# A change to a kernel

A Trainium2 kernel in raw Bass. Each change is traced through the code before it is run; then its result is given, and at the end why.

## The inputs

From the reference program:

~~~python
D_MODEL = 1024
BATCH = 1
SEQ = 512
DEPTH = 1
DEC_BATCH = 1
DEC_SEQ = 256
PAST_LEN = 128
GRID_W = 64
EPS = 1e-6
POOL_WIDTH = D_MODEL // 2
POOL_WINDOWS = (2, 4, 8, 16)
POOL_GROUPS = len(POOL_WINDOWS)
POOL_GROUP_DIM = POOL_WIDTH // POOL_GROUPS
HEAD_DIM = 64
N_Q_HEADS = 8
N_KV_HEADS = 2
GQA_GROUP = N_Q_HEADS // N_KV_HEADS
ATTN_WIDTH = N_Q_HEADS * HEAD_DIM
KV_WIDTH = N_KV_HEADS * HEAD_DIM
MIX_WIDTH = POOL_WIDTH + ATTN_WIDTH
IN_WIDTH = POOL_WIDTH + ATTN_WIDTH + 2 * KV_WIDTH
ROPE_HALF = HEAD_DIM // 2
ROPE_THETA = 10000.0
ATTN_SCALE = 1.0 / math.sqrt(HEAD_DIM)
Q_BLOCK = 128
PEER_HEADS = 8
PEER_NKEYS = 128
PEER_EXPERTS = PEER_NKEYS * PEER_NKEYS
PEER_KEY_DIM = 256
PEER_HALF = PEER_KEY_DIM // 2
PEER_TOPK = 16
PEER_CHUNK = 128
kernel_name = "hymba_pool_gqa_peer_encoder"
_drawn_inputs = setup_inputs
def setup_inputs(seed: int = 0) -> dict:
    key = jax.random.key(seed)
    ks = jax.random.split(key, 15)
    f32 = jnp.float32
    nrm = lambda k, shape, s: jax.random.normal(k, shape, f32) * s
    return {
        "x_prompt": nrm(ks[0], (BATCH, SEQ, D_MODEL), 1.0),
        "x_sample": nrm(ks[1], (DEC_BATCH, DEC_SEQ, D_MODEL), 1.0),
        "norm1_g": 1.0 + nrm(ks[2], (DEPTH, D_MODEL), 0.02),
        "w_in": nrm(ks[3], (DEPTH, D_MODEL, IN_WIDTH), D_MODEL ** -0.5),
        "pool_w": nrm(ks[4], (DEPTH, POOL_GROUPS, POOL_GROUP_DIM, POOL_GROUP_DIM), POOL_GROUP_DIM ** -0.5),
        "pool_scale": 1.0 + nrm(ks[5], (DEPTH, POOL_WIDTH), 0.02),
        "q_norm_g": 1.0 + nrm(ks[6], (DEPTH, HEAD_DIM), 0.02),
        "k_norm_g": 1.0 + nrm(ks[7], (DEPTH, HEAD_DIM), 0.02),
        "w_out": nrm(ks[8], (DEPTH, MIX_WIDTH, D_MODEL), MIX_WIDTH ** -0.5),
        "norm2_g": 1.0 + nrm(ks[9], (DEPTH, D_MODEL), 0.02),
        "peer_wq": nrm(ks[10], (DEPTH, D_MODEL, PEER_HEADS * PEER_KEY_DIM), D_MODEL ** -0.5),
        "peer_subkeys": nrm(ks[11], (DEPTH, PEER_HEADS, 2, PEER_NKEYS, PEER_HALF), PEER_HALF ** -0.5),
        "peer_u": nrm(ks[12], (DEPTH, PEER_EXPERTS, D_MODEL), D_MODEL ** -0.5),
        "peer_v": nrm(ks[13], (DEPTH, PEER_EXPERTS, D_MODEL), PEER_HEADS ** -0.5),
    }
def setup_inputs(seed=0):
    import zlib
    import numpy as np
    out = dict(_drawn_inputs(seed))
    spreads = {}
    factors = {'norm1_g': 2.779, 'pool_scale': 8.216, 'q_norm_g': 8.0, 'k_norm_g': 8.0, 'norm2_g': 21.362}
    for name, (base, spread) in spreads.items():
        noise = np.random.default_rng([zlib.crc32(name.encode()), seed]).standard_normal(out[name].shape)
        drawn = base * np.exp(spread * noise) if base else spread * noise
        out[name] = __import__('jax').numpy.asarray(drawn.astype(out[name].dtype))
    for name, factor in factors.items():
        out[name] = (out[name] * factor).astype(out[name].dtype)
    return out
~~~

## The kernel

This version passes the check below. Parts that the changes do not touch are left out, as marked.

~~~python
import numpy as np
from contextlib import ExitStack
import concourse.bass as bass
from concourse import mybir
P = 128
D = 1024
KD = D // P
SEQ_TILES = ((0, 4), (4, 2))
TT = 6
TOK = TT * P
HALF = TOK // 2
WC = 256
# ... lines 13 to 17 left out
NK = 128
TOPK = 16
EPS = 1e-6
LOWEST = -3.4028234663852886e38
GRID_W, ROPE_HALF, ROPE_THETA = 64, 32, 10000.0
WINDOWS = (2, 4, 8, 16)
UNITS_T = 8
PAIR = 2
# ... lines 26 to 31 stand in the diff
    def did(self, instruction):
        instruction.then_inc(self.sem, 1)
        self.n += 1
        return self.n
    def settle(self):
        self.eng.wait_ge(self.sem, self.n)
    def step(self, instruction):
        self.did(instruction)
        self.settle()
    def rewind(self):
        self.settle()
        self.eng.sem_inc(self.sem, -self.n)
        self.n = 0
def build(nc, io):
    F32, F32R, U32 = mybir.dt.float32, mybir.dt.float32r, mybir.dt.uint32
    ALU, ACT, AX = mybir.AluOpType, mybir.ActivationFunctionType, mybir.AxisListType
    ds = bass.ds
    ctx = ExitStack()
    with ctx:
        def sb(name, words, dt=F32):
            return ctx.enter_context(nc.sbuf_tensor(name, [P, words], dt))
        def sem(name):
            return ctx.enter_context(nc.semaphore(name))
        FTh_ = sb("feat_hi", KD * TOK, F32R)
        FTl_ = sb("feat_lo", KD * TOK, F32R)
        Wr_ = sb("w_raw", 2 * KD * WC)
        Wh_ = sb("w_hi", 2 * KD * WC, F32R)
        Wl_ = sb("w_lo", 2 * KD * WC, F32R)
        A_ = sb("arena_a", 17664)
        B_ = sb("arena_b", 5760)
        KV_ = sb("keys_values", 2 * TOK + 2 * TT * 192, F32R)
# ... lines 63 to 68 left out
        ps = ctx.enter_context(nc.psum_tensor("ps", [P, 8, 512], F32))
        def view(buf, at, *shape):
            n = int(np.prod(shape))
            v = buf[:, at:at + n]
            if len(shape) == 2:
                return v.rearrange("p (a b) -> p a b", a=shape[0])
            if len(shape) == 3:
                return v.rearrange("p (a b c) -> p a b c", a=shape[0], b=shape[1])
            if len(shape) == 4:
                return v.rearrange("p (a b c d) -> p a b c d", a=shape[0], b=shape[1], c=shape[2])
            return v
        FTh, FTl = view(FTh_, 0, KD, TOK), view(FTl_, 0, KD, TOK)
# ... lines 81 to 108 left out
        ur = view(Wr_, 2048, 2, KD, P)
        uh, ul = view(Wh_, 2048, 2, KD, P), view(Wl_, 2048, 2, KD, P)
        oh_g = Wh_[:, 0:2048].rearrange("p (a t c i) -> p a t c i", a=2, t=SG, c=2)
        oh_2 = view(Wl_, 0, 2, SG, P)
        oh_1 = view(Wr_, 0, 2, SG, P)
        Gst = view(A_, 0, 2, NK, BLK)
# ... lines 115 to 125 left out
        IDX = view(B_, 3328, 2, P)
        CE = view(B_, 3584, HEADS, TOPK)
        par = view(B_, 3712, 2, 4, P)
        G_ps = [ps[:, b:b + 2, :].rearrange("p b (m c i) -> p c (b m) i", m=2, c=2) for b in (4, 6)]
        si_u = iu[:, 0:32].rearrange("p (a b) -> p a b", a=2)
        ci_u = iu[:, 32:48]
# ... lines 132 to 141 stand in the diff
        small_in = sem("small_in")
        xt_in = [sem(f"xt_in{i}") for i in range(KD)]
        vec_in, xr_in, sk_in = sem("vec_in"), sem("xr_in"), sem("sk_in")
        x_in = [sem(f"x_in{t}") for t in range(TT)]
        w_in = [sem(f"w_in{i}") for i in range(2)]
        band_in = [sem(f"band_in{i}") for i in range(2)]
        ft_hi, ft_lo, w_hi, w_lo, w_used = (sem(n) for n in ("ft_hi", "ft_lo", "w_hi", "w_lo", "w_used"))
        sq1, var1, root1, rstd1_ok = (sem(n) for n in ("sq1", "var1", "root1", "rstd1_ok"))
        z_mm, z_ev = sem("z_mm"), sem("z_ev")
        var10, root10, zn_ok, rope_ok, rope_step = (sem(n) for n in ("var10", "root10", "zn_ok", "rope_ok", "rope_step"))
        pool_mm, pool_ev, mix_mm, mix_hi, mix_lo = (sem(n) for n in ("pool_mm", "pool_ev", "mix_mm", "mix_hi", "mix_lo"))
        qk_tr, k_hi, k_lo, q_ev, q_hi, q_lo, v_parts = (
            sem(n) for n in ("qk_tr", "k_hi", "k_lo", "q_ev", "q_hi", "q_lo", "v_parts"))
        qk_mm, max_ok, exp_ok, sum_inv, p_ok, p_tr, pt_hi, pt_lo, pv_mm, o_hi, o_lo = (
            sem(n) for n in ("qk_mm", "max_ok", "exp_ok", "sum_inv", "p_ok", "p_tr", "pt_hi", "pt_lo", "pv_mm", "o_hi",
                             "o_lo"))
        y_mm, y_ev = sem("y_mm"), sem("y_ev")
        sq2, var2, root2, rstd2_ok, xs_act, xs_dve, xn_tr, xn_hi, xn_lo = (
            sem(n) for n in ("sq2", "var2", "root2", "rstd2_ok", "xs_act", "xs_dve", "xn_tr", "xn_hi", "xn_lo"))
        y_out, y_in = sem("y_out"), sem("y_in")
        qp_mm, qp_ev, s_mm, s_ev = (sem(n) for n in ("qp_mm", "qp_ev", "s_mm", "s_ev"))
        s_out = [sem(f"s_out{i}") for i in range(2)]
        u_in = [sem(f"u_in{i}") for i in range(2)]
        u_hi, u_lo, h_mm, gelu_ok = (sem(n) for n in ("u_hi", "u_lo", "h_mm", "gelu_ok"))
        gel_out = [sem(f"gel_out{i}") for i in range(2)]
        s_load, s_read, oh2_ok, ohg_ok, g_mm, g_ev = (sem(n) for n in ("s_load", "s_read", "oh2_ok", "ohg_ok", "g_mm", "g_ev"))
        g_out = [sem(f"g_out{i}") for i in range(2)]
        ce_ok, ce_exp, gate_ok, par_tr = (sem(n) for n in ("ce_ok", "ce_exp", "gate_ok", "par_tr"))
        oh1_ok, g_part, par_ev = sem("oh1_ok"), sem("g_part"), sem("par_ev")
# ... lines 171 to 178 stand in the diff
        out_tiles = [io["y_prompt"][0, P * t:P * t + P, :] for t in range(4)] + \
                    [io["y_sample"][0, P * t:P * t + P, :] for t in range(2)]
        smalls = [(ident[:, :], io["ident"]), (iota[:, :], io["iota"]),
                  (poolw[:, :], io["pool_w"]), (gqk, io["gqk"].partition_broadcast(P)),
                  (B_[:, 5376:5760], io["rope"])]
        s_dram, gel_dram, g_dram, y_dram = io["s_dram"], io["gel_dram"], io["g_dram"], io["y_dram"]
# ... lines 185 to 188 left out
        def pe_split_product(out, lh, ll, rh, rl, first, last):
            nc.tensor.matmul(out, lh, rh, start=first, stop=False)
            nc.tensor.matmul(out, lh, rl, start=False, stop=False)
            return nc.tensor.matmul(out, ll, rh, start=False, stop=last)
        block = ctx.enter_context(nc.Block())
        @block.sync
        def _(sp):
            def load_xt(k):
                sp.dma_start(xst[:, k, :], io["xT"][:, k, :]).then_inc(xt_in[k], 16)
            def load_w(n, slot):
                sp.dma_start(Wr[:, slot, :, :], io["w_all"][ds(n, 1), :, :, :].squeeze(0)).then_inc(w_in[slot], 16)
            sp.dma_start(vecs[:, :], io["vecs"]).then_inc(vec_in, 16)
# ... lines 201 to 208 left out
            for gi in range(2):
                sp.dma_start(band[:, gi, :, :], io["band"][gi]).then_inc(band_in[gi], 16)
# ... lines 211 to 213 left out
            for gi in range(2, 4):
                sp.wait_ge(pool_mm, 2 * (gi - 1))
                sp.dma_start(band[:, gi % 2, :, :], io["band"][gi]).then_inc(band_in[gi % 2], 16)
# ... lines 217 to 221 left out
            sp.dma_start(skT, io["skT"]).then_inc(sk_in, 16)
# ... lines 223 to 225 left out
            def head_io(i, s, more):
# ... lines 227 to 231 left out
                sp.dma_start(s_dram[ds(h, 1), :, :, :].squeeze(0), s_sb[:, s, :, :]).then_inc(s_out[s], 16)
# ... lines 233 to 236 left out
            for s in range(2):
                sp.dma_start(ur[:, s, :, :], io["uT"][s]).then_inc(u_in[s], 16)
# ... lines 239 to 247 left out
            def unit(U, prefetch, more_scores, piece=None):
                for s in range(2):
# ... lines 250 to 256 left out
                    for half in range(2):
                        sp.dma_start(gel_dram[half][ds(U * 2 + s, 1), :, :].squeeze(0),
                                     gel[:, s, half * HALF:(half + 1) * HALF]).then_inc(gel_out[s], 16)
# ... lines 260 to 262 left out
            def store_g(Tb, hb, piece):
                sp.wait_ge(g_ev, Tb * 32 + (hb * 16 + 16 + 2))
                sp.dma_start(g_dram[ds(Tb * 2 + hb, 1), :, ds(piece * 32, 32), :].squeeze(0),
                             Gst[:, hb, ds(piece * 32, 32), :]).then_inc(g_out[hb], 16)
# ... lines 267 to 274 left out
            with sp.Fori(2, TT - 1) as T:
                for hb in range(2):
                    with sp.Fori(0, 4) as q:
                        unit(T * 8 + (q + 4 * hb), True, True, (T - 2 + hb, 1 - hb, q))
# ... lines 279 to 282 left out
            with sp.Fori(2, 4) as q:
                unit(q + 44, True, False, (4, 0, q))
            for hb in range(2):
                with sp.Fori(0, 4) as q:
                    unit(q + (48 + 4 * hb), True, False, (4 + hb, 1 - hb, q))
            with sp.Fori(0, 4) as q:
# ... lines 289 to 326 stand in the diff
        def _(act):
            act.sem_inc(exp_ok, 3)
            act.sem_inc(z_ev, 6)
            act.sem_inc(qp_ev, 4)
            act.sem_inc(gelu_ok, 4)
            for s in range(2):
                act.sem_inc(gel_out[s], 32)
                act.sem_inc(g_out[s], 16)
                act.sem_inc(s_out[s], 16)
            def w_split_hi(n):
# ... lines 337 to 339 left out
                nc.scalar.activation(Wh[:, n % 2, :, :], Wr[:, n % 2, :, :], ACT.Copy).then_inc(w_hi, 1)
            w_split_hi(0)
            act.wait_ge(vec_in, 16)
            for k in range(KD):
                act.wait_ge(xt_in[k], 16)
                nc.scalar.activation(FTh[:, k, :], xst[:, k, :], ACT.Copy, scale=g1[:, k:k + 1]).then_inc(ft_hi, 1)
# ... lines 346 to 367 left out
            def pooled_out(gi):
                for q, (t0, n) in enumerate(SEQ_TILES):
# ... lines 370 to 372 left out
                    nc.scalar.activation(pooled[:, gi % 2, t0 * P:(t0 + n) * P], ps[:, q, 0:n * P],
                                         ACT.Copy).then_inc(pool_ev, 1)
# ... lines 375 to 384 left out
            nc.scalar.activation(Vh2, z[:, :, V_COL:V_COL + P].rearrange("p t (a b) -> p t a b", a=2),
                                 ACT.Copy).then_inc(v_parts, 1)
            for r in range(5):
# ... lines 388 to 391 left out
                nc.scalar.activation(dst[:, 0:512], ps[:, b, :], ACT.Copy).then_inc(ok, 1)
                nc.scalar.activation(dst[:, 512:768], ps[:, b + 1, 0:256], ACT.Copy).then_inc(ok, 1)
            def pt_out(j, u):
# ... lines 395 to 398 left out
                nc.scalar.activation(PTh[:, u // 2 % 2, 0:n, (u % 2) * P:(u % 2 + 1) * P],
                                     ps[:, 3 + u % 3, 0:n * P].rearrange("p (a b) -> p a b", a=n),
                                     ACT.Copy).then_inc(pt_hi, 1)
# ... lines 402 to 442 left out
            for t in (0, 2, 4):
                nc.scalar.activation(xs[:, t, :], y[:, t, :], ACT.Copy, scale=rs2[:, t:t + 1]).then_inc(xs_act, 1)
            for i in range(16):
                half, k = i // 8, i % 8
# ... lines 447 to 450 left out
            def head(i, s, more):
                h = i * 2 + s
                for n in range(4):
# ... lines 454 to 456 left out
                    nc.scalar.activation(qpT[:, s, n % 2, (n // 2) * HALF:(n // 2 + 1) * HALF], ps[:, n, 0:HALF],
                                         ACT.Copy).then_inc(qp_ev, 1)
                if more:
                    act.wait_ge(w_in[(11 + s) % 2], i * 16 + 16 * ((11 + s) // 2 + 1))
                    act.wait_ge(w_used, h + 10)
                    nc.scalar.activation(Wh[:, (11 + s) % 2, :, :], Wr[:, (11 + s) % 2, :, :],
                                         ACT.Copy).then_inc(w_hi, 1)
# ... lines 464 to 468 left out
            for s in range(2):
                act.wait_ge(u_in[s], 16)
                nc.scalar.activation(uh[:, s, :, :], ur[:, s, :, :], ACT.Copy).then_inc(u_hi, 1)
            head(3, 1, False)
            def unit(U, Ub, prefetch, T=None):
                for s in range(2):
                    for half in range(2):
                        if half == 0:
                            act.wait_ge(gel_out[s], U * 32 + 32)
                        act.wait_ge(h_mm, U * 4 + (2 * s + half + 1))
                        nc.scalar.activation(gel[:, s, half * HALF:(half + 1) * HALF], ps[:, 2 * s + half, 0:HALF],
                                             ACT.Gelu).then_inc(gelu_ok, 1)
                        if half == 1 and prefetch:
                            act.wait_ge(u_in[s], U * 16 + 32)
                            nc.scalar.activation(uh[:, s, :, :], ur[:, s, :, :], ACT.Copy).then_inc(u_hi, 1)
                        if Ub is not None:
                            sg = 2 * s + half
                            act.wait_ge(g_mm, Ub * 4 + (sg + 3))
                            nc.scalar.activation(G_lo[:, sg % 2, :, :], G_ps[sg % 2][:, 1, :, :],
                                                 ACT.Copy).then_inc(g_part, 1)
                        if T is not None and s == half == 0:
# ... lines 490 to 495 left out
            with act.Fori(1, TT) as T:
                for hb in range(2):
                    act.wait_ge(g_out[hb], T * 64 - 48)
                    with act.Fori(0, 4 - hb) as q:
                        unit(T * 8 + (q + 4 * hb), T * 8 + (q + (4 * hb - 8)), True)
                unit(T * 8 + 7, T * 8 - 1, True, T)
            for hb in range(2):
                act.wait_ge(g_out[hb], TT * 64 - 48)
                with act.Fori(0, 4) as q:
# ... lines 505 to 531 stand in the diff
            for v in (Vh, Vl):
                nc.gpsimd.memset(v.bitcast(F32), 0.0).then_inc(zero_v, 1)
            steps = Steps(pool, rope_step)
            for t in range(TT):
                pool.wait_ge(zn_ok, t + 1)
                src = zn[:, t % 2, :].rearrange("p (g a i) -> p g a i", a=2, i=16)
                dst = qkr[:, t, :].rearrange("p (g a i) -> p g a i", a=2, i=16)
# ... lines 539 to 544 left out
                for first, second, op, o in ((c, s, ALU.subtract, 0), (s, c, ALU.add, 1)):
                    steps.did(nc.gpsimd.tensor_tensor(ta, part(src, 0), first, ALU.mult))
                    steps.step(nc.gpsimd.tensor_tensor(tb, part(src, 1), second, ALU.mult))
                    ins = nc.gpsimd.tensor_tensor(part(dst, o), ta, tb, op)
                    if o == 0:
                        steps.step(ins)
# ... lines 551 to 553 left out
            def scale(j):
                for u, (q, hh, t) in enumerate(units):
                    n = SEQ_TILES[q][1]
                    pool.wait_ge(sum_inv, j * NU + (u + 1))
                    nc.gpsimd.tensor_tensor(Pb[:, u % 4, 0:n * P], Pb[:, u % 4, 0:n * P],
                                            rrec[:, u:u + 1].to_broadcast([P, n * P]), ALU.mult).then_inc(p_ok, 1)
            with pool.Fori(0, 4) as j:
                scale(j)
            def gate_one_hots(Tb, h):
                for sg in range(4):
                    pool.wait_ge(oh1_ok, Tb * 32 + (h * 4 + sg + 1))
                    nc.gpsimd.tensor_tensor(
                        oh_g[:, sg % 2, :, :, :], oh_1[:, sg % 2, :, :].unsqueeze(2).to_broadcast([P, SG, 2, P]),
                        par[:, ds(Tb % 2, 1), 2:4, ds(h * 16 + sg * SG, SG)].squeeze(1).rearrange("p c t -> p t c")
                        .unsqueeze(3).to_broadcast([P, SG, 2, P]), ALU.mult).then_inc(ohg_ok, 1)
# ... lines 569 to 586 stand in the diff
            dve.sem_inc(pt_lo, 3)
            dve.sem_inc(y_ev, 6)
            dve.sem_inc(s_ev, 4)
# ... lines 590 to 595 stand in the diff
                dve.wait_ge(w_hi, n + 1)
                tt(Wl[:, n % 2, :, :], Wr[:, n % 2, :, :], Wh[:, n % 2, :, :].bitcast(F32),
                   ALU.subtract).then_inc(w_lo, 1)
            def newton(r, root, a, tmp, ok):
                dve.wait_ge(root, 1)
                steps.step(nc.vector.reciprocal(r, r))
                steps.step(tt(tmp[1], r, r, ALU.mult))
                steps.step(tt(tmp[1], tmp[1], a, ALU.mult))
                steps.step(ts(tmp[1], tmp[1], -0.5, 1.5, ALU.mult, ALU.add))
                return tt(r, r, tmp[1], ALU.mult)
            w_split_lo(0)
            for k in range(KD):
                dve.wait_ge(ft_hi, k + 1)
                nc.vector.scalar_tensor_tensor(FTl[:, k, :], xst[:, k, :], g1[:, k:k + 1],
                                               FTh[:, k, :].bitcast(F32), ALU.mult, ALU.subtract).then_inc(ft_lo, 1)
            w_split_lo(1)
            dve.wait_ge(sq1, TT)
            ts(tmp6, ss1, 1.0 / D, EPS, ALU.mult, ALU.add).then_inc(var1, 1)
# ... lines 614 to 617 left out
            for t in range(TT):
                dve.wait_ge(z_ev, 6 + 12 + t + 1)
                steps.step(tt(zn[:, 0, :], z[:, t, 0:QK], z[:, t, 0:QK], ALU.mult))
                steps.step(nc.vector.tensor_reduce(ss10[:, 10 * t:10 * t + 10],
                                                   zn[:, 0, :].rearrange("p (h d) -> p h d", d=64), AX.X, ALU.add))
            ts(tmp10, ss10, 1.0 / 64, EPS, ALU.mult, ALU.add).then_inc(var10, 1)
# ... lines 624 to 627 left out
            for t in range(TT):
# ... lines 629 to 633 left out
                tt(zn[:, t % 2, :], zn[:, t % 2, :], gqk, ALU.mult).then_inc(zn_ok, 1)
            w_split_lo(5)
            def mix_rest(gi):
                for q, (t0, n) in enumerate(SEQ_TILES):
                    dve.wait_ge(mix_hi, 2 * gi + q + 1)
                    nc.vector.scalar_tensor_tensor(
                        FTl[:, 4 + gi, t0 * P:(t0 + n) * P], ps[:, 2 + q, 0:n * P], pool_scale[:, gi:gi + 1],
                        FTh[:, 4 + gi, t0 * P:(t0 + n) * P].bitcast(F32), ALU.mult, ALU.subtract).then_inc(mix_lo, 1)
# ... lines 642 to 644 left out
            tt(Vl2, z[:, :, V_COL:V_COL + P].rearrange("p t (a b) -> p t a b", a=2), Vh2.bitcast(F32),
               ALU.subtract).then_inc(v_parts, 1)
            for b, c in ((0, 512), (1, 256)):
                dve.wait_ge(k_hi, b + 1)
                tt(kTl[:, b * 512:b * 512 + c], ps[:, 4 + b, 0:c], kTh[:, b * 512:b * 512 + c].bitcast(F32),
                   ALU.subtract).then_inc(k_lo, 1)
# ... lines 651 to 656 left out
            def pt_rest(j, u):
# ... lines 658 to 660 left out
                tt(PTl[:, g, 0:n, cols], ps[:, 3 + u % 3, 0:n * P].rearrange("p (a b) -> p a b", a=n),
                   PTh[:, g, 0:n, cols].bitcast(F32), ALU.subtract).then_inc(pt_lo, 1)
            def o_rest(j, q):
                t0, n = SEQ_TILES[q]
                dve.wait_ge(o_hi, j * 2 + (q + 1))
                tt(FTl[:, ds(j, 1), t0 * P:(t0 + n) * P].squeeze(1), ps[:, 6 + q, 0:n * P],
                   FTh[:, ds(j, 1), t0 * P:(t0 + n) * P].squeeze(1).bitcast(F32), ALU.subtract).then_inc(o_lo, 1)
            def pair(j, first=False):
                dve.wait_ge(q_hi, j + 1)
                tt(qTl, qT_all[:, ds(j, 1), :].squeeze(1), qTh.bitcast(F32), ALU.subtract).then_inc(q_lo, 1)
# ... lines 671 to 704 left out
            for i in range(16):
                half, k = i // 8, i % 8
# ... lines 707 to 737 left out
            def unit(U, Tb, h, topk, prefetch, T=None, following=None, split=True):
# ... lines 739 to 777 left out
                if T is not None:
# ... lines 779 to 781 left out
                    tt(CE, CE, srec8.unsqueeze(2).to_broadcast([P, HEADS, TOPK]), ALU.mult).then_inc(gate_ok, 1)
# ... lines 783 to 817 left out
                if topk:
                    steps.settle()
                    steps.did(tt(eq, eq, sif.unsqueeze(2).to_broadcast([P, 2, TOPK, TOPK]), ALU.mult))
                if following is not None:
                    one_hot(*following, 0, 1, oh_2, oh2_ok)
                if topk:
                    steps.settle()
                    steps.did(nc.vector.tensor_reduce(IDX[:, :, ds(((U + 1) % UNITS_T) * TOPK, TOPK)], eq, AX.X,
                                                      ALU.add))
# ... lines 827 to 842 left out
            with dve.Fori(0, 7) as h:
                unit(h + 40, 4, h, True, True, following=(4, h + 1))
            unit(47, 4, 7, False, True, 5, following=(5, 0))
            with dve.Fori(0, 7) as h:
                unit(h + 48, 5, h, False, True, following=(5, h + 1))
            unit(55, 5, 7, False, True)
# ... lines 849 to 871 stand in the diff
            pe.sem_inc(p_tr, 4)
# ... lines 873 to 879 stand in the diff
                for t in range(TT):
                    last = pe_split_product(ps[:, t, 0:WC], FTh[:, k, t * P:(t + 1) * P], FTl[:, k, t * P:(t + 1) * P],
                                            Wh[:, 0, k, :], Wl[:, 0, k, :], k == 0, k == KD - 1)
                    if k == KD - 1:
                        last.then_inc(z_mm, 1)
            pe.wait_ge(z_mm, 6)
            pe.sem_inc(w_used, 1)
            with pe.Fori(1, N_WIN) as c:
                pe.wait_ge(w_lo, c + 1)
                for t in range(TT):
                    pe.wait_ge(z_ev, c * 6 + (t + 1))
                    for k in range(KD):
                        last = pe_split_product(
                            ps[:, t, 0:WC], FTh[:, k, t * P:(t + 1) * P], FTl[:, k, t * P:(t + 1) * P],
                            Wh[:, ds(c % 2, 1), k, :].squeeze(1), Wl[:, ds(c % 2, 1), k, :].squeeze(1),
                            k == 0, k == KD - 1)
                    last.then_inc(z_mm, 1)
                pe.wait_ge(z_mm, c * 6 + 6)
                pe.sem_inc(w_used, 1)
            def windows(gi):
                pe.wait_ge(band_in[gi % 2], 16 * (gi // 2 + 1))
                for q, (t0, n) in enumerate(SEQ_TILES):
                    if gi:
                        pe.wait_ge(pool_ev, 2 * (gi - 1) + q + 1)
                    for t in range(n):
                        srcs = [(s, 3 if s < t else 4 if s > t else 0 if t == 0 else 2 if t == n - 1 else 1)
                                for s in range(max(t - 1, 0), min(t + 2, n))]
                        for m, (s, kind) in enumerate(srcs):
                            last = mm(ps[:, q, t * P:(t + 1) * P],
                                      z[:, t0 + s, POOL_COL + gi * P:POOL_COL + (gi + 1) * P],
                                      band[:, gi % 2, kind, :], start=m == 0, stop=m == len(srcs) - 1)
                    last.then_inc(pool_mm, 1)
# ... lines 912 to 921 left out
            def flip_qk(r):
# ... lines 923 to 928 left out
                for t in range(TT):
                    last = nc.tensor.transpose(ps[:, 4 + 2 * (r % 2) + t // 4, (t % 4) * P:(t % 4 + 1) * P],
                                               qkr[:, t, col:col + P], ident[:, :])
                last.then_inc(qk_tr, 1)
# ... lines 933 to 954 left out
            def flip(j, u):
# ... lines 956 to 958 left out
                for s in range(n):
                    last = nc.tensor.transpose(ps[:, 3 + u % 3, s * P:(s + 1) * P],
                                               Pb[:, u % 4, s * P:(s + 1) * P], ident[:, :])
                last.then_inc(p_tr, 1)
            def values(j, g):
# ... lines 964 to 968 left out
                for s in range(n):
                    last = pe_split_product(ps[:, 6 + q, t * P:(t + 2) * P], Vh[:, t0 + s, feats],
# ... lines 971 to 995 left out
            with pe.Fori(0, N_WOUT) as c:
                pe.wait_ge(w_lo, c + 6)
                for t in range(TT):
                    pe.wait_ge(y_ev, c * 6 + (t + 1))
                    for k in range(KD):
                        last = pe_split_product(
# ... lines 1002 to 1008 left out
            for i in range(16):
                half, k = i // 8, i % 8
# ... lines 1011 to 1014 left out
                for t in range(3):
                    last = nc.tensor.transpose(ps[:, 4 + i % 4, t * P:(t + 1) * P],
# ... lines 1017 to 1019 left out
            def key_scores(h, s, ts_):
                for t in ts_:
                    pe.wait_ge(s_ev, h * TT + (t + 1))
                    for p in range(2):
                        last = mm(ps[:, 4 + (6 * s + t) % 4, p * P:(p + 1) * P], qpT[:, s, p, t * P:(t + 1) * P],
                                  skT[:, ds(h * 2 + p, 1), :].squeeze(1), start=True, stop=True)
                    last.then_inc(s_mm, 1)
            def late_scores(h, s):
                pe.wait_ge(qp_mm, h * 4 + 4)
                pe.sem_inc(w_used, 1)
                pe.wait_ge(qp_ev, h * 4 + 8)
                key_scores(h, s, range(3, TT))
            def head(h, s, first=False):
                ws = (9 + s) % 2
                pe.wait_ge(w_lo, h + 10)
                for n in range(4):
                    half, p = n // 2, n % 2
                    pe.wait_ge(xn_lo, 8 + 8 * half)
                    pe.wait_ge(qp_ev, h * 4 + (n + 1))
                    for k in range(KD):
                        last = pe_split_product(
# ... lines 1041 to 1043 left out
                    last.then_inc(qp_mm, 1)
# ... lines 1045 to 1055 left out
            def unit(U, Tb, h, T=None):
                for s in range(2):
                    for half in range(2):
                        if half == 0:
                            pe.wait_ge(u_lo, U * 2 + (s + 1))
                        pe.wait_ge(gelu_ok, U * 4 + (2 * s + half + 1))
                        for k in range(KD):
                            last = pe_split_product(
# ... lines 1064 to 1066 left out
                        last.then_inc(h_mm, 1)
                        if Tb is not None:
                            sg = 2 * s + half
# ... lines 1070 to 1075 left out
                            for n in range(SG):
                                last = mm(ps[:, 4 + 2 * (sg % 2) + n // 2, (n % 2) * 256:(n % 2 + 1) * 256],
                                          oh_2[:, sg % 2, n, :], oh_g[:, sg % 2, n, :, :], start=True, stop=True)
                            last.then_inc(g_mm, 1)
                        if T is not None and s == 1 and half == 0:
# ... lines 1081 to 1089 left out
            unit(7, None, None, 0)
            with pe.Fori(1, TT) as T:
                with pe.Fori(0, 7) as h:
                    unit(T * 8 + h, T - 1, h)
                unit(T * 8 + 7, T - 1, 7, T)
            with pe.Fori(0, UNITS_T) as h:
# ... lines 1096 to 1125 stand in the diff
    inv = (f(1.0) / (f(ROPE_THETA) ** (np.arange(0, ROPE_HALF, 2, dtype=f) / f(ROPE_HALF)))).astype(f)
    ang = np.stack([(pos // GRID_W).astype(f)[:, None] * inv, (pos % GRID_W).astype(f)[:, None] * inv], 1)
    rope = np.stack([np.cos(ang), np.sin(ang)]).astype(f).reshape(2, TT, P, 32).transpose(2, 0, 1, 3).reshape(P, -1)
    band = np.zeros((4, P, 5, P), f)
    n = 3 * P
    for g, w in enumerate(WINDOWS):
# ... lines 1132 to 1141 left out
def kernel(**inputs):
# ... lines 1143 to 1147 left out
    w_q = w[:, 512:1024].reshape(D, 8, 64)[:, heads].reshape(D, 512)
    w_in = np.concatenate([w_q, w[:, 1024:1280], w[:, 0:512]], 1)
    wo = a["w_out"][0]
    wo = np.concatenate([wo[512:1024].reshape(8, 64, D)[heads].reshape(512, D), wo[0:512]], 0)
# ... lines 1152 to 1169 left out
    io = {k: nc.dram_tensor("in_" + k, v.shape, f32, kind="ExternalInput").ap() for k, v in data.items()}
    scratch = dict(s_dram=(HEADS, P, TT, 256), g_dram=(NBLK, P, NK, BLK), gel_dram=(2, NK, P, HALF), y_dram=(TT, P, D))
    io.update({k: nc.dram_tensor(k, s, f32, kind="Internal").ap() for k, s in scratch.items()})
    outs = dict(y_prompt=(1, 512, D), y_sample=(1, 256, D))
    io.update({k: nc.dram_tensor(k, s, f32, kind="ExternalOutput").ap() for k, s in outs.items()})
# ... lines 1175 to 1177 left out
~~~

## The check

Each version is built for the chip and then run in the instruction-level simulator with its race detector on. The run must end, and the outputs must be finite and agree with the reference within bounds. A version can fail by a data race, a semaphore race, a deadlock, NaN or inf, wrong values, a read of memory that it has not written, or a refusal by the build. The simulator fills memory that was never written with NaN and refuses most reads of bytes that still belong to an earlier tile. The race detector takes semaphore waits and drains, with what follows from them, as order. Queue order serves between TensorE's matmuls and transposes, except in the row-tile case below; on another engine it does not order a compute instruction's write after an earlier compute instruction's read, whatever the distance. It also counts as data races, when nothing orders them, two engines on one PSUM bank and 32-partition quadrant, reads included; two matmuls from different row tiles of one tiling mode into one bank and quadrant; and two Pool instructions in which different Q7 cores both read or both write the same 16 partitions, the cores being counted from each operand's start partition. A wait on an engine's compute instruction covers its earlier compute instructions. Most reads of SBUF or PSUM bytes last written under another tensor's name are refused, padding included.

## Change 1, to the kernel above

~~~diff
--- before.py
+++ after.py
@@ -26,6 +26,8 @@
 SG = 4
 NBLK = 12
 BLK = 64
+VB = 4
+N_VB = NK // VB
 class Steps:
     def __init__(self, eng, sem):
         self.eng, self.sem, self.n = eng, sem, 0
@@ -132,10 +134,10 @@
         jj_u = iu[:, 48:80].rearrange("p (a b) -> p a b", a=2)
         G_lo = view(B_, 4736, 2, SG, P)
         gate_r = KV_[:, 0:P]
-        zero_r = KV_[:, P:2 * P]
-        vr = view(Wr_, 0, 4, D)
-        vh, vl = view(Wh_, 0, 2, D), view(Wl_, 0, 2, D)
-        Ah, Al = view(Wh_, 2048, 2, HALF), view(Wl_, 2048, 2, HALF)
+        vr = view(Wr_, 0, VB, D)
+        vh = [view(Wh_, 0, VB, D), view(FTh_, 0, VB, D)]
+        vl = [view(Wl_, 0, VB, D), view(FTl_, 0, VB, D)]
+        Ah, Al = (view(ft, VB * D, 2, HALF) for ft in (FTh_, FTl_))
         G2 = view(A_, 6144, 2, 6, 4 * BLK)
         gel2 = view(A_, 9216, 4, HALF)
         Aw = view(A_, 10752, 2, HALF)
@@ -171,8 +173,8 @@
         v_in = [sem(f"v_in{i}") for i in range(4)]
         gel_in = [sem(f"gel_in{i}") for i in range(4)]
         G_in = [sem(f"G_in{i}") for i in range(2)]
-        a_mul, a_hi, a_lo, v_hi, v_lo, v_mm, zero_ok, acc_done, acc_ev, y_fin, done = (
-            sem(n) for n in ("a_mul", "a_hi", "a_lo", "v_hi", "v_lo", "v_mm", "zero_ok", "acc_done", "acc_ev", "y_fin", "done"))
+        a_mul, a_hi, a_lo, v_hi, v_lo, a_mm, acc_done, acc_ev, done = (
+            sem(n) for n in ("a_mul", "a_hi", "a_lo", "v_hi", "v_lo", "a_mm", "acc_done", "acc_ev", "done"))
         dve_step, zero_v = sem("dve_step"), sem("zero_v")
         x_tiles = [io["x_prompt"][0, P * t:P * t + P, :] for t in range(4)] + \
                   [io["x_sample"][0, P * t:P * t + P, :] for t in range(2)]
@@ -289,38 +291,50 @@
                 unit(q + 56, True, False, (5, 1, q))
             with sp.Fori(60, 63) as U:
                 unit(U, True, False)
-            def expert_loads(p, i, xs_=range(8)):
-                for x in xs_:
-                    E = i * 8 + (128 * p + x)
-                    e = i * 8 + x
-                    if x % 4 == 0:
-                        b = x // 4
-                        sp.wait_ge(a_mul, E + 4)
-                        sp.dma_start(G2[:, b, :, :],
-                                     g_dram[6 * p:6 * p + 6, :, ds(e, 4), :].rearrange("b p e t -> p b (e t)")
-                                     ).then_inc(G_in[b], 16)
-                    sp.wait_ge(a_mul, E + 5)
-                    sp.dma_start(gel2[:, x % 4, :], gel_dram[p][ds(e, 1), :, :].squeeze(0)).then_inc(gel_in[x % 4], 16)
-                    sp.wait_ge(v_lo, E + 1)
-                    sp.dma_start(vr[:, x % 4, :], io["v"][ds(e, 1), :, :].squeeze(0)).then_inc(v_in[x % 4], 16)
+            def step_loads(i, blk, half, x):
+                S = i * 16 + (blk * 8 + half * 4 + x)
+                e = i * 8 + (blk * 4 + x)
+                if x == 0:
+                    sp.wait_ge(a_mul, S + 4)
+                    sp.dma_start(G2[:, half, :, :],
+                                 g_dram[6 * half:6 * half + 6, :, ds(e, 4), :].rearrange("b p e t -> p b (e t)")
+                                 ).then_inc(G_in[half], 16)
+                sp.wait_ge(a_mul, S + 5)
+                sp.dma_start(gel2[:, x, :], gel_dram[half][ds(e, 1), :, :].squeeze(0)).then_inc(gel_in[x], 16)
+            def v_load(n, x):
+                sp.wait_ge(v_lo, n * 4 + (x + 1))
+                sp.dma_start(vr[:, x, :], io["v"][ds(n * 4 + x, 1), :, :].squeeze(0)).then_inc(v_in[x], 16)
+            def block_loads(i, blk, more=True):
+                for half in range(2):
+                    for x in range(VB):
+                        step_loads(i, blk, half, x)
+                        if half == 0 and more:
+                            v_load(i * 2 + (blk + 1), x)
+            for hb in range(2):
+                sp.wait_ge(g_out[hb], 16 + 6 * 64)
             sp.wait_ge(u_lo, 2 * 64)
-            expert_loads(0, 0, range(4))
+            for x in range(VB):
+                step_loads(0, 0, 0, x)
+                v_load(0, x)
             unit(63, False, False)
             for s in range(2):
                 sp.wait_ge(gel_out[s], 32 + 32 * 64)
-            expert_loads(0, 0, range(4, 8))
+            for x in range(VB):
+                v_load(1, x)
+                step_loads(0, 0, 1, x)
             for t in range(TT):
                 sp.dma_start(y[:, t, :], y_dram[t]).then_inc(y_in, 16)
-            with sp.Fori(1, 16) as i:
-                expert_loads(0, i)
-            expert_loads(1, 0)
-            sp.wait_ge(acc_ev, 6)
+            block_loads(0, 1)
+            with sp.Fori(1, N_VB // 2 - 1) as i:
+                block_loads(i, 0)
+                block_loads(i, 1)
+            block_loads(N_VB // 2 - 1, 0)
+            block_loads(N_VB // 2 - 1, 1, False)
+            sp.wait_ge(acc_ev, 6 + 12 * N_VB - 6)
             for t in range(3):
                 sp.dma_start(out_tiles[t], y[:, t, :]).then_inc(done, 16)
-            with sp.Fori(1, 16) as i:
-                expert_loads(1, i)
             for t in range(3, 6):
-                sp.wait_ge(acc_ev, 2 * t + 2)
+                sp.wait_ge(acc_ev, 12 * N_VB + 2 * (t - 3) + 2)
                 sp.dma_start(out_tiles[t], y[:, t, :]).then_inc(done, 16)
             sp.wait_ge(done, 16 * TT)
         @block.scalar
@@ -505,27 +519,28 @@
                     unit(q + (48 + 4 * hb), q + (40 + 4 * hb), True)
             with act.Fori(56, 63) as U:
                 unit(U, None, True)
-            def v_part(i, x):
-                E = i * 8 + x
-                act.wait_ge(v_mm, E + 1)
-                act.wait_ge(v_in[x % 4], i * 32 + 16 * (x // 4 + 1))
-                nc.scalar.activation(vh[:, x % 2, :], vr[:, x % 4, :], ACT.Copy).then_inc(v_hi, 1)
-            def a_part(i, x):
-                E = i * 8 + x
-                act.wait_ge(v_mm, E + 1)
-                act.wait_ge(a_mul, E + 9)
-                nc.scalar.activation(Ah[:, x % 2, :], Aw[:, x % 2, :], ACT.Copy).then_inc(a_hi, 1)
-            v_part(0, 0)
-            v_part(0, 1)
+            def v_part(n, blk, x):
+                act.wait_ge(v_in[x], n * 16 + 16)
+                nc.scalar.activation(vh[blk][:, x, :], vr[:, x, :], ACT.Copy).then_inc(v_hi, 1)
+            def block_parts(i, blk, more=True):
+                for half in range(2):
+                    for x in range(VB):
+                        S = i * 16 + (blk * 8 + half * 4 + x)
+                        act.wait_ge(a_mm, S + 1)
+                        act.wait_ge(a_mul, S + 9)
+                        nc.scalar.activation(Ah[:, x % 2, :], Aw[:, x % 2, :], ACT.Copy).then_inc(a_hi, 1)
+                        if half == 1 and more:
+                            v_part(i * 2 + (blk + 1), 1 - blk, x)
+            v_part(0, 0, 0)
+            v_part(0, 0, 1)
             unit(63, None, False)
-            for x in range(8):
-                if x >= 2:
-                    v_part(0, x)
-                a_part(0, x)
-            with act.Fori(1, 32) as i:
-                for x in range(8):
-                    v_part(i, x)
-                    a_part(i, x)
+            v_part(0, 0, 2)
+            v_part(0, 0, 3)
+            with act.Fori(0, N_VB // 2 - 1) as i:
+                block_parts(i, 0)
+                block_parts(i, 1)
+            block_parts(N_VB // 2 - 1, 0)
+            block_parts(N_VB // 2 - 1, 1, False)
         @block.gpsimd
         def _(pool):
             pool.sem_inc(a_mul, 8)
@@ -569,18 +584,18 @@
             with pool.Fori(0, TT) as Tb:
                 with pool.Fori(0, UNITS_T) as h:
                     gate_one_hots(Tb, h)
-            nc.gpsimd.memset(zero_r.bitcast(F32), 0.0).then_inc(zero_ok, 1)
-            with pool.Fori(0, 32) as i:
-                for x in range(8):
-                    E = i * 8 + x
-                    pool.wait_ge(gel_in[x % 4], i * 32 + 16 * (x // 4 + 1))
-                    if x % 4 == 0:
-                        pool.wait_ge(G_in[x // 4], i * 16 + 16)
-                    pool.wait_ge(a_lo, E + 1)
+            with pool.Fori(0, N_VB // 2) as i:
+                for step in range(4 * VB):
+                    blk, half, x = step // 8, step // 4 % 2, step % 4
+                    S = i * 16 + step
+                    pool.wait_ge(gel_in[x], i * 64 + 16 * (step // 4 + 1))
+                    if x == 0:
+                        pool.wait_ge(G_in[half], i * 32 + 16 * (blk + 1))
+                    pool.wait_ge(a_lo, S + 1)
                     nc.gpsimd.tensor_tensor(
                         Aw[:, x % 2, :].rearrange("p (b t) -> p b t", t=BLK),
-                        gel2[:, x % 4, :].rearrange("p (b t) -> p b t", t=BLK),
-                        G2[:, x // 4, :, (x % 4) * BLK:(x % 4 + 1) * BLK], ALU.mult).then_inc(a_mul, 1)
+                        gel2[:, x, :].rearrange("p (b t) -> p b t", t=BLK),
+                        G2[:, half, :, x * BLK:(x + 1) * BLK], ALU.mult).then_inc(a_mul, 1)
         @block.vector
         def _(dve):
             dve.sem_inc(o_lo, 2)
@@ -590,6 +605,7 @@
             dve.sem_inc(g_ev, 2)
             dve.sem_inc(a_lo, 2)
             dve.sem_inc(v_lo, 4)
+            dve.sem_inc(acc_ev, 6)
             tt, ts = nc.vector.tensor_tensor, nc.vector.tensor_scalar
             steps = Steps(dve, dve_step)
             def w_split_lo(n):
@@ -849,23 +865,39 @@
             with dve.Fori(56, 63) as U:
                 unit(U, None, None, False, True)
             unit(63, None, None, False, False)
-            for p in range(2):
-                with dve.Fori(16 * p, 16 * p + 16) as i:
-                    for x in range(8):
-                        E = i * 8 + x
-                        dve.wait_ge(v_hi, E + 1)
-                        tt(vl[:, x % 2, :], vr[:, x % 4, :], vh[:, x % 2, :].bitcast(F32),
-                           ALU.subtract).then_inc(v_lo, 1)
-                        dve.wait_ge(a_hi, E + 1)
+            def v_rest(n, blk, x):
+                dve.wait_ge(v_hi, n * 4 + (x + 1))
+                tt(vl[blk][:, x, :], vr[:, x, :], vh[blk][:, x, :].bitcast(F32), ALU.subtract).then_inc(v_lo, 1)
+            def add_sums(H, half):
+                for n in range(6):
+                    t, dh = 3 * half + n // 2, n % 2
+                    if n < 5:
+                        dve.wait_ge(acc_done, H * 5 + (n + 1))
+                    else:
+                        dve.wait_ge(a_mm, H * 4 + 6)
+                    tt(y[:, t, dh * 512:(dh + 1) * 512], y[:, t, dh * 512:(dh + 1) * 512], ps[:, n, :],
+                       ALU.add).then_inc(acc_ev, 1)
+            def block_rests(i, blk, first=False, more=True):
+                for half in range(2):
+                    for x in range(VB):
+                        dve.wait_ge(a_hi, i * 16 + (blk * 8 + half * 4 + x + 1))
                         tt(Al[:, x % 2, :], Aw[:, x % 2, :], Ah[:, x % 2, :].bitcast(F32),
                            ALU.subtract).then_inc(a_lo, 1)
-                if p == 0:
-                    dve.wait_ge(y_in, 16 * TT)
-                dve.wait_ge(acc_done, p + 1)
-                for n in range(6):
-                    t, dh = 3 * p + n // 2, n % 2
-                    tt(y[:, t, dh * 512:(dh + 1) * 512], y[:, t, dh * 512:(dh + 1) * 512], ps[:, n, :],
-                       ALU.add).then_inc(acc_ev, 1)
+                        if x == 0 and not (first and half == 0):
+                            add_sums(i * 4 + (blk * 2 + half - 1), 1 - half)
+                        if half == 1 and more:
+                            v_rest(i * 2 + (blk + 1), 1 - blk, x)
+            for x in range(VB):
+                v_rest(0, 0, x)
+            dve.wait_ge(y_in, 16 * TT)
+            block_rests(0, 0, first=True)
+            block_rests(0, 1)
+            with dve.Fori(1, N_VB // 2 - 1) as i:
+                block_rests(i, 0)
+                block_rests(i, 1)
+            block_rests(N_VB // 2 - 1, 0)
+            block_rests(N_VB // 2 - 1, 1, more=False)
+            add_sums(2 * N_VB - 1, 1)
         @block.tensor
         def _(pe):
             mm = nc.tensor.matmul
@@ -873,7 +905,7 @@
             pe.sem_inc(pv_mm, 2)
             pe.sem_inc(s_mm, 12)
             pe.sem_inc(g_mm, 2)
-            pe.sem_inc(v_mm, 2)
+            pe.sem_inc(a_mm, 2)
             pe.wait_ge(w_lo, 1)
             for k in range(KD):
                 pe.wait_ge(ft_lo, k + 1)
@@ -1096,30 +1128,24 @@
                 unit(h + 48, TT - 1, h)
             with pe.Fori(56, 64) as U:
                 unit(U, None, None)
-            pe.wait_ge(zero_ok, 1)
             pe.wait_ge(gelu_ok, 4 + 256)
-            for p in range(2):
-                if p:
-                    pe.wait_ge(acc_ev, 6)
-                for n in range(6):
-                    mm(ps[:, n, :], zero_r, FTh[:, 0, 0:512], start=True, stop=False, skip_group_check=True)
-                with pe.Fori(16 * p, 16 * p + 16) as i:
-                    for x in range(8):
-                        E = i * 8 + x
-                        pe.wait_ge(v_lo, E + 5)
-                        pe.wait_ge(a_lo, E + 3)
-                        for t in range(3):
-                            for dh in range(2):
-                                out = ps[:, 2 * t + dh, :]
-                                ah, al = (a[:, x % 2, t * P:(t + 1) * P] for a in (Ah, Al))
-                                bh, bl = (b[:, x % 2, dh * 512:(dh + 1) * 512] for b in (vh, vl))
-                                mm(out, ah, bh, start=False, stop=False, skip_group_check=True)
-                                mm(out, ah, bl, start=False, stop=False, skip_group_check=True)
-                                last = mm(out, al, bh, start=False, stop=False, skip_group_check=True)
-                        last.then_inc(v_mm, 1)
-                for n in range(6):
-                    last = mm(ps[:, n, :], zero_r, FTh[:, 0, 0:512], start=False, stop=True, skip_group_check=True)
-                last.then_inc(acc_done, 1)
+            with pe.Fori(0, N_VB // 2) as i:
+                for step in range(4 * VB):
+                    blk, half, x = step // 8, step // 4 % 2, step % 4
+                    S, H = i * 16 + step, i * 4 + step // 4
+                    if half == 0:
+                        pe.wait_ge(v_lo, i * 8 + (blk * 4 + x + 5))
+                    pe.wait_ge(a_lo, S + 3)
+                    for n in range(6):
+                        t, dh = n // 2, n % 2
+                        if x == 0:
+                            pe.wait_ge(acc_ev, H * 6 + (n + 1))
+                        ah, al = (a[:, x % 2, t * P:(t + 1) * P] for a in (Ah, Al))
+                        bh, bl = (b[blk][:, x, dh * 512:(dh + 1) * 512] for b in (vh, vl))
+                        last = pe_split_product(ps[:, n, :], ah, al, bh, bl, x == 0, x == VB - 1)
+                        if x == VB - 1 and n < 5:
+                            last.then_inc(acc_done, 1)
+                    last.then_inc(a_mm, 1)
 def tables():
     f = np.float32
     pos = np.concatenate([np.arange(n * P) for _, n in SEQ_TILES])
~~~

### Trace

**Step 1. The hunks.**
- Constants: `VB = 4`, `N_VB = 32`.
- Views: `zero_r` goes. `vh`/`vl` become lists, block 0 in `Wh_`/`Wl_`, block 1 in `FTh_`/`FTl_`. `Ah`/`Al` move to `FTh_`/`FTl_` at 4096.
- Semaphores: `v_mm`, `zero_ok`, `y_fin` go; `a_mm` comes.
- Sync: `expert_loads` becomes `step_loads`, `v_load`, `block_loads`. New `g_out` waits appear, the y load follows the first eight step loads, and the output waits change.
- Scalar: `v_part`, `block_parts`, with x = 2, 3 of block 0 after `unit(63)`.
- Pool: memset removed, 16 steps per trip.
- Vector: `acc_ev` seeded 6; `v_rest`, `add_sums`, `block_rests`; the `y_in` wait moves ahead of all the rests.
- Tensor: `a_mm` seeded 2; zero matmuls removed; groups of four steps in banks 0 to 5, with `acc_done` and `acc_ev` per bank.

**Step 2. Sizes.** `Wh_` and `Wr_` hold 2*8*256 = 4096 words, exactly `VB * D`. `FTh_` holds 8*768 = 6144; `vh[1]` takes 0..4096 and `Ah` 4096..4864. No allocation grows, and the F32R matmul operands stay in F32R tensors.

**Step 3. Does block 0 of `vh` overwrite live `uh`?** `uh` is `Wh_` 2048..4096. `v_part(0,0,0)` and `(0,0,1)` write only 0..2048. Those for x = 2, 3 follow `unit(63)`, where Scalar waits `h_mm` up to 63*4+4 = 256, the last unit matmul group. `vl[0]` x = 2 waits `v_hi` 3, hence the same point. `Ah` and `vh[1]`, over the features, are also written after it. Closed by `act.wait_ge(h_mm, U * 4 + (2 * s + half + 1))`.

**Step 4. Arena A.** `Gst` spans 0..16384 and covers `G2`, `gel2` and `Aw`. The new wait is `g_out[hb] >= 16 + 6*64 = 400`: seed 16 plus six tiles of four 16-increments. All stores have then landed, including blocks 6 to 11, which half 1 reads. This precedes every load into the arena in this phase.

**Step 5. Load counts.** For step S, slot `gel2[x]` was last used at S-4, so `a_mul` must be 8+(S-3) = S+5, as written. `G2[half]` was last used at S-5, giving S+4, as written. Pool's waits for i = 0, step 4 are `gel_in[0]` 32 and `G_in[1]` 16; for i = 31, step 15, `gel_in[3]` 31*64+64 = 2048, matching 128 loads per slot. `v_load(n, x)` waits `v_lo` 4n+x+1, which with seed 4 means rest (n-1, x) is finished.

**Step 6. Double buffers.** Scalar rewrites `vh[1-blk]` for block n at S = 8(n-1)+4+x, after `a_mm >= S+1`, so steps through S-2 = 8(n-1)+2+x are complete; block n-2 ended at 8(n-1)-1. Vector's `vl` write follows through `v_hi`. For `Ah`, `a_mm >= S+1` clears step S-2. These reuse distances hold.

**Step 7. PSUM.** Tensor at group H, bank n, waits `acc_ev >= 6H+n+1`; the seed 6 plus 6(H-1)+n+1 earlier adds gives exactly that. Vector waits `acc_done` 5H+n+1 for n < 5, and for n = 5 `a_mm` 4H+6 = 2+4(H+1). The first matmul of each bank and group has `start=True` (x == 0), which, by the Trainium skill's PSUM page, clears that bank's bits and overwrites, so zero seeding is no longer needed. Each bank holds one open group. Vector gives `a_lo` for x = 0 before `add_sums`, and Tensor's wait on the previous sums does not block the adds, which wait for matmuls issued ahead of it.

**Step 8. Does the early `y_in` wait close a cycle?** Vector now runs:
`v_rest(0, 0, x)` for four x, then `dve.wait_ge(y_in, 16 * TT)`, then `block_rests(0, 0, first=True)`.
The first `a_lo` increment beyond the seed lies inside `block_rests`, thus after `y_in >= 96`.

Sync runs `step_loads(0, 0, 0, x)` and `v_load(0, x)`, the remaining unit work, then for each x `v_load(1, x)` and `step_loads(0, 0, 1, x)`, and only afterwards `sp.dma_start(y[:, t, :], y_dram[t]).then_inc(y_in, 16)`.

Values by hand, with `a_mul` = 8 and `a_lo` = 2 as seeds:
- S = 0..3: Sync needs `a_mul` 5, 6, 7, 8; all pass.
- Pool step 0 needs `a_lo >= 1` and passes: `a_mul` = 9. Step 1 needs 2 and passes: `a_mul` = 10.
- Pool step 2 needs `a_lo >= 3`. It is 2, so Pool stops there.
- Sync x = 0 in half 1: `v_load(1, 0)` needs `v_lo` 5, met by `v_rest(0,0,0)`. S = 4 needs 8, then 9: passes.
- x = 1: `v_lo` 6, then S = 5 needs 10: passes.
- x = 2: `v_lo` 7, then S = 6 needs `a_mul >= 11`. It stays at 10, so Sync stops there.

**Step 9. Can anything else release it?** `a_mul` rises only by Pool's product steps past its seed, and Pool's step 2 needs Vector's rest of step 0. Vector is held at `y_in >= 96`. The six y loads supply 6*16 = 96, and they stand behind Sync's stopped wait. The earlier version's Vector also waited for exactly 16*TT after its loop, which fits those six loads being the sole source. Scalar can finish Ah for steps 0 and 1, but that raises `a_hi`, not `a_lo`. Tensor waits `a_lo >= 3` as well. The ring is Sync to Pool to Vector to Sync, independent of timing.

In the earlier code the same Sync position (E = 6, `a_mul >= 11`) was reachable, since Vector served `a_lo` before any `y_in` wait. Moving that wait ahead of the rests creates the cycle.

**Step 10. Remaining places.** The final output waits are `acc_ev` 6+384-6 = 384 for the first half of y (63 groups leave 6+378 = 384) and 384+2, +4, +6 for the rest; the last group reaches 390. These agree, though they would not be reached.

**Step 11. Weighing.** Buffer reuse, bank ownership and counts come out consistent, and no unordered access before the stall was found. The certain fault is the wait ring: Sync at `a_mul >= 11`, Pool at `a_lo >= 3`, Vector at `y_in >= 96`. The forecast is a hang early in the expert phase.

Verdict before the run: it deadlocks (chance of passing: 3 in 100).

### Result

The version deadlocked.

~~~text
DeadlockException: Deadlock detected!
simulate(): machine quiescent with 6 timeline(s) still parked — deadlock:
  Core 0: DVE waits for SP, SP waits for PL, PL waits for DVE.
  The program has branches, so an instruction said to be still to come may never run.
  Core 0: DVE is stuck at I-4680 (EventSemaphore, just before kernel.py:884): y_in (Sem173) is 0 and must be >= 96. SP I-1158 (DMACopy, kernel.py:326) would add 16, but comes 3 instructions after I-1153, where SP is stuck; 5 more instructions would add to it.
  Core 0: SP is stuck at I-1153 (DMACopy, kernel.py:303): a_mul (Sem213) is 10 and must be >= 11. PL I-2945 (TensorTensor, kernel.py:595) adds 1 on each pass of its loop, and PL is stuck in that loop at I-2955; 15 more instructions would add to it.
  Core 0: PL is stuck at I-2955 (TensorTensor, kernel.py:595): a_lo (Sem215) is 2 and must be >= 3. DVE I-4681 (TensorTensor, kernel.py:884) would add 1, but comes 1 instruction after I-4680, where DVE is stuck; 47 more instructions would add to it.
  Core 0: ACT is stuck at I-2543 (RegisterAlu, just before kernel.py:531): a_mm (Sem218) is 2 and must be >= 3. PE I-7970 (Matmult, kernel.py:194) would add 1, but comes 23 instructions after I-8744, where PE is stuck; 15 more instructions would add to it.
  Core 0: PE is stuck at I-8744 (FusedRegOps, just before kernel.py:192): a_lo (Sem215) is 2 and must be >= 3. DVE I-4681 (TensorTensor, kernel.py:884) would add 1, but comes 1 instruction after I-4680, where DVE is stuck; 47 more instructions would add to it.
~~~

## Trying a fix

Steps 8 and 9 found it: DVE waits y_in 96, SP a_mul 11, PL a_lo 3. The y_in wait need only guard the first add_sums. Placing it there, after the rests of steps 0 to 4, lets Pool supply a_mul 12, all that Sync needs before the y loads.

~~~diff
--- before.py
+++ after.py
@@ -885,4 +885,6 @@
                            ALU.subtract).then_inc(a_lo, 1)
                         if x == 0 and not (first and half == 0):
+                            if first:
+                                dve.wait_ge(y_in, 16 * TT)
                             add_sums(i * 4 + (blk * 2 + half - 1), 1 - half)
                         if half == 1 and more:
@@ -890,5 +892,4 @@
             for x in range(VB):
                 v_rest(0, 0, x)
-            dve.wait_ge(y_in, 16 * TT)
             block_rests(0, 0, first=True)
             block_rests(0, 1)
~~~

Vector now brings a_lo to 7 before it waits for y, so Pool passes steps 2 and 3 and Sync passes S = 7 at a_mul 12. The y loads then follow without any sum. Every access of y by the adds still comes after y_in 96. The patch adds no count or space. A race or a wrong value that the stall hid remains possible, but the bank, buffer and output counts agree through group 63. Chance of passing: 88 in 100.

The patched version passed the check.

The run confirms that the ring is gone and that no other fault shows; the patched version was not run on a chip. The patch cures the fault and gives up no overlap or part of the change. "all that Sync needs before the y loads" is too strong: `v_load(1, 3)` also waits for `v_lo` 8, already supplied by `v_rest(0, 0, x)`. Issuing the y loads before S = 6 would likely serve too, though y's place is left out.

## Why change 1 failed

The rule comes from the code's own counts: a wait must not stand ahead of the increments that its own source needs first. Before the change Vector served `a_lo` throughout its loop and waited for `y_in` only afterwards. A chip would hang too (not run): the ring depends on no timing, and the Trainium skill's page on debugging hangs names unsatisfiable semaphore waits as a cause.

The trace in hindsight. Steps 8 and 9 decided it, and the message bears them out.

Step 5 is false in "for i = 31, step 15, `gel_in[3]` 31*64+64 = 2048, matching 128 loads per slot". Pool's loop is `pool.Fori(0, N_VB // 2)`, so i ends at 15. The last wait is 15*64 + 64 = 1024, and 256 steps over four slots give 64 loads per slot. The counts still agree, so the forecast is untouched.

Step 1 is wrong in two phrases. The `y_in` wait moves ahead of the `a_lo` rests, not "ahead of all the rests": the four `v_rest(0, 0, x)` calls stand before it, as step 8 lists. And `acc_done` is not given for every bank: `if x == VB - 1 and n < 5:` leaves out bank 5, for which Vector waits on `a_mm`, as step 7 says.

The patched version keeps the buffers, PSUM groups and load counts that steps 2 to 7 and 10 closed. Its pass settles those for the checker.

To carry over. When a wait on a load is moved ahead of a loop, list what the issuing queue must pass before that load, and count with the seeds whether those waits need an increment that now stands behind the moved wait.
